# A change to a kernel

A Trainium2 kernel in Tile. Each change is traced through the code before it is run; then its result is given, and at the end why.

## The inputs

From the reference program:

~~~python
D_MODEL = 1024
BATCH = 1
SEQ = 1024
DEPTH = 2
DEC_BATCH = 8
DEC_SEQ = 4
PAST_LEN = 8192
PAGE_SIZE = 128
N_EVEN = (DEPTH + 1) // 2
N_ODD = DEPTH // 2
A_WIDTH = D_MODEL // 2
A_GROUP = 16
A_GROUPS = A_WIDTH // A_GROUP
A_STATE = 64
S5_MIN_STEP = 1e-3
S5_MAX_STEP = 1e-1
B_WIDTH = D_MODEL // 2
B_EXPAND = 128
B_HEADS = B_WIDTH // B_EXPAND
B_KDIM = B_EXPAND
B_VDIM = B_WIDTH // B_HEADS
B_CHUNK = 16
EVEN_SPLITS = tuple(int(s) for s in np.cumsum([A_WIDTH, A_WIDTH, B_WIDTH, B_WIDTH, B_WIDTH]))
EVEN_IN = 2 * A_WIDTH + 4 * B_WIDTH
C_HEAD = 64
C_HEADS = D_MODEL // C_HEAD
C_DECAY_LORA = max(32, int(round(1.8 * D_MODEL ** 0.5 / 32)) * 32)
C_AAA_LORA = max(32, int(round(1.8 * D_MODEL ** 0.5 / 32)) * 32)
C_MV_LORA = max(32, int(round(1.3 * D_MODEL ** 0.5 / 32)) * 32)
C_GATE_LORA = max(32, int(round(0.6 * D_MODEL ** 0.8 / 32)) * 32)
C_VRES_LAYERS = max(N_ODD - 1, 0)
DECAY_SCALE = math.exp(-0.5)
RMS_EPS = 1e-6
GN_EPS = 64e-5
~~~

The reference program's inputs, by name, type and shape:

~~~text
x_prompt: float32 [1, 1024, 1024]
x_sample: float32 [8, 4, 1024]
state_ssm_re: float32 [1, 8, 32, 64]
state_ssm_im: float32 [1, 8, 32, 64]
state_hgrn: float32 [1, 8, 4, 128, 128]
state_wkv: float32 [1, 8, 16, 64, 64]
state_shift: float32 [1, 8, 1024]
norm_w: float32 [2, 1024]
final_norm_w: float32 [1024]
even_w_in: float32 [1, 1024, 3072]
even_w_out: float32 [1, 1024, 1024]
ssm_lambda_re: float32 [1, 32, 64]
ssm_lambda_im: float32 [1, 32, 64]
ssm_log_step: float32 [1, 32]
ssm_b_re: float32 [1, 32, 64, 16]
ssm_b_im: float32 [1, 32, 64, 16]
ssm_c_re: float32 [1, 32, 16, 64]
ssm_c_im: float32 [1, 32, 16, 64]
ssm_d: float32 [1, 32, 16]
ssm_glu_w: float32 [1, 512, 512]
ssm_glu_b: float32 [1, 512]
hgrn_lower_bounds: float32 [1, 512]
hgrn_norm_w: float32 [1, 128]
rw_mix: float32 [1, 6, 1024]
rw_w_rkvz: float32 [1, 4, 1024, 1024]
rw_w0: float32 [1, 1024]
rw_w1: float32 [1, 1024, 64]
rw_w2: float32 [1, 64, 1024]
rw_a0: float32 [1, 1024]
rw_a1: float32 [1, 1024, 64]
rw_a2: float32 [1, 64, 1024]
rw_v0: float32 [0, 1024]
rw_v1: float32 [0, 1024, 32]
rw_v2: float32 [0, 32, 1024]
rw_g1: float32 [1, 1024, 160]
rw_g2: float32 [1, 160, 1024]
rw_k_k: float32 [1, 1024]
rw_k_a: float32 [1, 1024]
rw_r_k: float32 [1, 16, 64]
rw_ln_w: float32 [1, 1024]
rw_ln_b: float32 [1, 1024]
rw_w_o: float32 [1, 1024, 1024]
~~~

## The kernel

This version passes the check below. Parts that the changes do not touch are left out, as marked.

~~~python
import math
from contextlib import ExitStack, contextmanager
import concourse.bass as bass
import concourse.tile as tile
from concourse import mybir
from concourse.masks import make_identity
F32 = mybir.dt.float32
F32R = mybir.dt.float32r
U32 = mybir.dt.uint32
I32 = mybir.dt.int32
AF = mybir.ActivationFunctionType
ALU = mybir.AluOpType
PSUM = bass.MemoryType.PSUM
D = 1024
SEQ = 1024
NB, NS = 8, 4
NT = SEQ + NB * NS
KT = D // 128
CH = 352
NCH = 3
# ... lines 21 to 23 left out
class Builder:
    def __init__(self, tc, I, O, dbg=None):
        self.tc, self.nc, self.I, self.O = tc, tc.nc, I, O
# ... lines 27 to 35 left out
    def dma(self, out, in_):
        self.nc.sync.dma_start(out, in_)
    def evac(self, out, in_, cols, bias_to=None):
        ca, cd = 110 + 0.83 * cols, 80 + 1.04 * cols
        if bias_to == "act" or (bias_to is None and self.load["act"] + ca <= self.load["dve"] + cd):
            self.load["act"] += ca
            return self.nc.scalar.activation(out, in_, AF.Copy)
        self.load["dve"] += cd
        return self.nc.vector.tensor_copy(out, in_)
# ... lines 45 to 69 left out
    def constants(self):
        nc, cp = self.nc, self.cp
        self.ident = cp.tile([128, 128], F32, name="ident")
# ... lines 73 to 92 left out
        ps = self.pp.tile([128, 128], F32, tag="x", name="bc", bufs=6)
# ... lines 94 to 96 left out
        nc, I = self.nc, self.I
# ... lines 98 to 128 left out
    def proj_in(self, xh, xl, order):
        nc = self.nc
        W = self.I["even_w_in"][0]
# ... lines 132 to 157 left out
    def s5_params(self, keep, sp):
        nc, I = self.nc, self.I
        T = lambda name, *sh: sp.tile([128, *sh], F32, name=name)
# ... lines 161 to 174 left out
        V, G = nc.vector, nc.gpsimd
        V.tensor_scalar(out=lr, in0=lr, scalar1=-1e-4, scalar2=None, op0=ALU.min)
        ls = T("ls", 32)
        self.dma(ls[:1], I["ssm_log_step"])
        ps = self.pp.tile([128, 32], F32, tag="x", name="lps", bufs=6)
# ... lines 180 to 203 left out
        V.tensor_tensor(out=lrs, in0=lr, in1=step, op=ALU.mult)
        V.tensor_tensor(out=ang, in0=li, in1=step, op=ALU.mult)
# ... lines 206 to 208 left out
        V.tensor_scalar(out=lrs, in0=lrs, scalar1=8.0, scalar2=None, op0=ALU.mult)
        exp(self.mag8, lrs)
        rounded(rn, ang, 1.0 / (2 * math.pi))
        c1, c2 = 6.28125, 0.0019350051879882812
        minus_multiples(r, rn, ang, (c1, c2, 2 * math.pi - c1 - c2))
        V.tensor_scalar(out=r, in0=r, scalar1=3.1415925, scalar2=-3.1415925, op0=ALU.min, op1=ALU.max)
        sn, hs, cs = T("sn", 32), T("hs", 32), T("cs", 32)
        nc.scalar.activation(sn, r, AF.Sin)
        nc.scalar.activation(hs, r, AF.Sin, scale=0.5)
        V.tensor_tensor(out=cs, in0=hs, in1=hs, op=ALU.mult)
        V.tensor_scalar(out=cs, in0=cs, scalar1=-2.0, scalar2=1.0, op0=ALU.mult, op1=ALU.add)
# ... lines 220 to 233 left out
        V.tensor_tensor(out=pr[:, :, 1], in0=mag, in1=cs, op=ALU.mult)
        V.tensor_tensor(out=pi[:, :, 1], in0=mag, in1=sn, op=ALU.mult)
# ... lines 236 to 242 left out
        V.tensor_tensor(out=den, in0=lr, in1=lr, op=ALU.mult)
        V.tensor_tensor(out=nr, in0=li, in1=li, op=ALU.mult)
        V.tensor_tensor(out=den, in0=den, in1=nr, op=ALU.add)
        V.reciprocal(out=den, in_=den)
        V.tensor_scalar(out=nr, in0=pr[:, :, 1], scalar1=1.0, scalar2=None, op0=ALU.subtract)
        nli = T("nli", 32)
        V.tensor_scalar(out=nli, in0=li, scalar1=-1.0, scalar2=None, op0=ALU.mult)
        cmul(V, cr, ci, (nr, pi[:, :, 1]), (lr, nli))
        V.tensor_tensor(out=cr, in0=cr, in1=den, op=ALU.mult)
        V.tensor_tensor(out=ci, in0=ci, in1=den, op=ALU.mult)
# ... lines 253 to 259 left out
        V.tensor_scalar(out=self.xi, in0=self.xi, scalar1=sgn, scalar2=-1.0, op0=ALU.mult, op1=ALU.mult)
        self.gr, self.gi = K("gr", 32, 9), K("gi", 32, 9)
        V.tensor_scalar(out=self.gr, in0=pr, scalar1=sgn, scalar2=None, op0=ALU.mult)
        V.tensor_scalar(out=self.gi, in0=pi, scalar1=-1.0, scalar2=None, op0=ALU.mult)
        self.a4r, self.a4i = K("a4r", 32), K("a4i", 32)
        V.tensor_copy(self.a4r, pr[:, :, 4])
        V.tensor_scalar(out=self.a4i, in0=pi[:, :, 4], scalar1=sgn, scalar2=-1.0, op0=ALU.mult, op1=ALU.mult)
        V.tensor_scalar(out=sn, in0=sn, scalar1=sgn, scalar2=None, op0=ALU.mult)
# ... lines 268 to 300 left out
        for t, (x, y) in ((self.h0, ("re", "im")), (self.h0s, ("im", "re"))):
            for q in range(2):
                st = sp.tile([128, 128], F32, tag="st", name="st", bufs=2)
# ... lines 304 to 311 left out
    def s5_quarter(self, sp, m):
        nc, I = self.nc, self.I
        V, G = nc.vector, nc.gpsimd
        g0 = 8 * m
        gs = slice(g0, g0 + 8)
        T = lambda name, *sh, bufs=1, dt=F32: sp.tile([128, *sh], dt, tag=name, name=name, bufs=bufs)
# ... lines 318 to 354 left out
        V.tensor_tensor(out=dd[:16], in0=self.ident[:16, :16].unsqueeze(1).broadcast_to([16, 8, 16]),
                        in1=self.dT[:16, gs].unsqueeze(2).broadcast_to([16, 8, 16]), op=ALU.mult)
        V.tensor_tensor(out=KK[:16, :, 0:16], in0=KK[:16, :, 0:16], in1=dd[:16], op=ALU.add)
# ... lines 358 to 384 left out
        f2 = lambda t: t[:].rearrange("p g c -> p (g c)")
        G.tensor_tensor(out=r1, in0=r1, in1=r2, op=ALU.add)
        Ht = T("Ht", 8, 128)
        V.tensor_tensor_scan(out=f2(Ht), data0=f2(dec), data1=f2(r1), initial=0.0, op0=ALU.mult, op1=ALU.add)
        m1, m2, ms = T("r1", 8, 128), T("r2", 8, 128), T("tb", 8, 128)
        G.tensor_tensor(out=m2, in0=Ht, in1=sinn, op=ALU.mult)
        V.tensor_tensor(out=m1, in0=Ht, in1=cosn, op=ALU.mult)
# ... lines 392 to 396 left out
        V.tensor_tensor(out=HP[:, :, 1:128], in0=m1[:, :, 0:127], in1=ms[:, :, 0:127], op=ALU.add)
        V.tensor_tensor(out=self.fin[:, gs].unsqueeze(2), in0=m1[:, :, 127:128], in1=ms[:, :, 127:128], op=ALU.add)
        sf, sg = self.sfin[:, :, gs], T("sg", NB, 8)
        bc = lambda t: t[:, gs].unsqueeze(1).broadcast_to([128, NB, 8])
        V.tensor_tensor(out=sf, in0=self.h0[:, :, gs], in1=bc(self.a4r), op=ALU.mult)
        V.tensor_tensor(out=sg, in0=self.h0s[:, :, gs], in1=bc(self.a4i), op=ALU.mult)
        V.tensor_tensor(out=sf, in0=sf, in1=sg, op=ALU.add)
        V.tensor_tensor(out=sf, in0=sf, in1=sinc[:].rearrange("p g b -> p b g"), op=ALU.add)
# ... lines 405 to 415 left out
    def s5_finish(self, sp):
        nc, O = self.nc, self.O
        ps = self.pp.tile([128, 128], F32, tag="x", name="fps", bufs=6)
        nc.tensor.transpose(ps[:32], self.fin, self.ident)
        ft = sp.tile([128, 128], F32, tag="st", name="st", bufs=2)
# ... lines 421 to 426 left out
            ft = sp.tile([128, 128], F32, tag="st", name="st", bufs=2)
# ... lines 428 to 431 left out
        nc, G, V = self.nc, self.nc.gpsimd, self.nc.vector
        K = lambda name, *sh, dt=F32: kp.tile([128, *sh], dt, name=name)
        f = K("cauf", 128)
        G.affine_select(out=f, in_=self.ones, pattern=[[1, 128]], compare_op=ALU.is_ge, fill=0.0, base=0,
                        channel_multiplier=-1)
# ... lines 437 to 439 left out
        G.affine_select(out=self.bm[:32], in_=self.ones[:32, :NB], pattern=[[-NS, NB]], compare_op=ALU.is_ge, fill=0.0,
                        base=0, channel_multiplier=1)
        G.affine_select(out=self.bm[:32], in_=self.bm[:32], pattern=[[NS, NB]], compare_op=ALU.is_ge, fill=0.0,
                        base=NS - 1, channel_multiplier=-1)
        g = K("cbf", 32)
        V.tensor_tensor(out=g[:32].rearrange("p (b t) -> p b t", t=NS),
                        in0=f[:32, 0:32].rearrange("p (b t) -> p b t", t=NS),
                        in1=self.bm[:32].unsqueeze(2).broadcast_to([32, NB, NS]), op=ALU.mult)
# ... lines 448 to 459 left out
    def hgrn_head(self, sp, h):
        nc, I, O, pp = self.nc, self.I, self.O, self.pp
        V, G, A = nc.vector, nc.gpsimd, nc.scalar
        T = lambda name, *sh, bufs=1, dt=F32: sp.tile([128, *sh], dt, tag=name, name=name, bufs=bufs)
        PS = lambda *sh: pp.tile([128, *sh], F32, tag="x", name="hp", bufs=6)
# ... lines 465 to 467 left out
        S0 = T("hS0", NB, 128)
# ... lines 469 to 471 left out
        A.activation(lf, lf, AF.Exp, scale=-1.0)
        A.activation(lf, lf, AF.Ln, bias=self.one)
        V.scalar_tensor_tensor(out=lf, in0=f, scalar=0.0, in1=lf, op0=ALU.min, op1=ALU.subtract)
        b = T("hb", NT)
        V.tensor_tensor_scan(out=b, data0=self.rs, data1=lf, initial=0.0, op0=ALU.mult, op1=ALU.add)
        G.tensor_tensor(out=f, in0=lf, in1=f, op=ALU.subtract)
# ... lines 478 to 491 left out
        V.tensor_tensor(out=dl, in0=b3[:, :, 127:128], in1=b3[:, :, 111:112], op=ALU.subtract)
        V.tensor_copy(wq[:, 0], r4[:, 0])
        V.tensor_tensor(out=wq[:, 1:8], in0=r4[:, 1:8], in1=dl[:, 0:7].broadcast_to([128, 7, 4]), op=ALU.add)
# ... lines 495 to 498 left out
        V.tensor_tensor(out=v33(b), in0=v33(b), in1=rr[:].unsqueeze(2).broadcast_to([128, 33, 32]), op=ALU.subtract)
# ... lines 500 to 528 left out
        for c in range(2):
# ... lines 530 to 537 left out
            for i in range(4):
                m, cs = 32 * (i + 1), slice(32 * i, 32 * i + 32)
# ... lines 540 to 545 left out
        St = None
        for c in range(2):
            po = PS(4, 128)
            for j in range(4):
# ... lines 550 to 555 left out
                Sn = T("hS", 128, bufs=2)
# ... lines 557 to 560 left out
                St = Sn
# ... lines 562 to 567 left out
        for s in range(NB):
            cs = slice(SEQ + NS * s, SEQ + NS * s + NS)
# ... lines 570 to 584 left out
        for c in range(NCH):
            cs = slice(CH * c, CH * c + CH)
# ... lines 587 to 623 left out
    def proj_out(self, sp, W, src, res, out_d, name):
# ... lines 625 to 631 left out
        for m in range(KT):
# ... lines 633 to 635 left out
            self.dense(w, xh, xl, lambda ps, c0, n: V.tensor_tensor(
                out=r[:, c0:c0 + n], in0=r[:, c0:c0 + n], in1=ps, op=ALU.add))
            self.dma(out_d[m], r)
            self.dump(name, r, m)
    def col_rstd(self, sp, acc, rbc):
        nc = self.nc
        ss = sp.tile([128, 9], F32, tag="ss", name="ss", bufs=1)
        for i in range(9):
            n = 128 if i < 8 else 32
            c0 = 128 * i
            ps = self.pp.tile([128, 1], F32, tag="x", name="nps", bufs=6)
# ... lines 647 to 650 left out
    def norm1(self, kp, sp):
        nc, V, G, A = self.nc, self.nc.vector, self.nc.gpsimd, self.nc.scalar
        acc = sp.tile([128, NT], F32, name="acc")
        hs = []
        for k in range(KT):
            h = sp.tile([128, NT], F32, tag="h1t", name="h1t", bufs=8)
            self.dma(h, self.h1_d[k])
            hs.append(h)
            sq = sp.tile([128, NT], F32, tag="sq", name="sq", bufs=2)
            A.activation(sq, h, AF.Square)
            if k == 0:
                V.tensor_copy(acc, sq)
            else:
                V.tensor_tensor(out=acc, in0=acc, in1=sq, op=ALU.add)
# ... lines 665 to 668 left out
        for k in range(KT):
            x = kp.tile([128, NT], F32, tag="xn1", name="xn1", bufs=8)
            V.scalar_tensor_tensor(out=x, in0=hs[k], scalar=self.nw1[:, k:k + 1], in1=rbc, op0=ALU.mult, op1=ALU.mult)
            self.xn.append(x)
            self.dump("xn1", x, k)
            G.tensor_copy(last[:, k, 0:1], x[:, SEQ - 1:SEQ])
            G.tensor_copy(last[:, k, 1:9].unsqueeze(2), x[:, SEQ:NT].rearrange("p (b t) -> p b t", t=NS)[:, :, NS - 1:NS])
        lo = sp.tile([128, KT, 128], F32, name="lo")
        for q in range(2):
            ps = self.pp.tile([128, 4, 128], F32, tag="x", name="lps", bufs=6)
            for j in range(4):
                nc.tensor.transpose(ps[:9, j], last[:, 4 * q + j], self.ident)
            self.evac(lo[:9, 4 * q:4 * q + 4], ps[:9], 512)
        lf = lo[:].rearrange("p k f -> p (k f)")
        self.dma(self.O["p_shift"][0], lf[0:1])
        self.dma(self.O["s_shift"][0], lf[1:9])
        sl = sp.tile([128, D], F32, name="sl")
        self.dma(sl[:8], self.I["state_shift"][0])
        self.sh = kp.tile([128, KT, NB], F32, name="sh")
        ps = self.pp.tile([128, KT, NB], F32, tag="x", name="sps", bufs=6)
        for k in range(KT):
            nc.tensor.transpose(ps[:, k], sl[:8, 128 * k:128 * k + 128], self.ident[:8, :8])
        self.evac(self.sh, ps, KT * NB)
    def shifted(self, sp, k):
        V, G = self.nc.vector, self.nc.gpsimd
# ... lines 694 to 698 left out
        G.tensor_tensor(out=fst(d), in0=self.sh[:, k].unsqueeze(2), in1=fst(x), op=ALU.subtract)
        return d
    def mixed(self, sp, m):
        xs = []
        for k in range(KT):
            d = self.shifted(sp, k)
            x = d
            self.nc.vector.scalar_tensor_tensor(out=x, in0=d, scalar=self.mix[:, m * KT + k:m * KT + k + 1],
                                                in1=self.xn[k], op0=ALU.mult, op1=ALU.add)
            xs.append(x)
            yield x
    def split_mixed(self, sp, m):
        xh, xl = [], []
        for k, x in enumerate(self.mixed(sp, m)):
# ... lines 713 to 715 left out
            xh.append(a)
            xl.append(b)
        return xh, xl
    def proj1(self, sp):
        nc, I, V, G, A, tc = self.nc, self.I, self.nc.vector, self.nc.gpsimd, self.nc.scalar, self.tc
        def evt(name="ev"):
            return self.ev.tile([128, NT], F32, tag="ev", name=name, bufs=3)
        def cut(t, n=128):
# ... lines 724 to 727 left out
        def second(parts):
# ... lines 729 to 731 left out
            for src, r0, j in parts:
                rs = slice(r0, r0 + src.shape[0])
# ... lines 734 to 739 left out
        def product(ps, w, x, c0, first, last):
            (wh, wl), (xh, xl) = w, x
            cs = slice(c0, c0 + CH)
            nc.tensor.matmul(ps, wh, xh[:, cs], start=first, stop=False)
            nc.tensor.matmul(ps, wh, xl[:, cs], start=False, stop=False)
            nc.tensor.matmul(ps, wl, xh[:, cs], start=False, stop=last)
        hp = tc.high_priority
        lo = evt("lora")
        for nm, m, r0 in (("w", 1, 0), ("a", 4, 64)):
# ... lines 749 to 751 left out
            self.dense(w, xh, xl, (lambda ps, c0, n: A.activation(lo[0:64, c0:c0 + n], ps[:64], AF.Tanh)) if nm == "w" else
                       (lambda ps, c0, n: A.activation(lo[64:128, c0:c0 + n], ps[:64], AF.Copy)), m=64)
        wa = cut(lo)
        for m in range(KT):
            ms = slice(128 * m, 128 * m + 128)
            wh, wl = second([(I["rw_w2"][0, :, ms], 0, 0), (I["rw_a2"][0, :, ms], 64, 0)])
            for r0, bias, dst, name in ((0, self.w0, self.sw_d, "sw"), (64, self.a0, self.a_d, "aa")):
                rs, ev = slice(r0, r0 + 64), evt()
                for c in range(NCH):
                    ps = self.pp.tile([128, CH], F32, tag="d", name="dps", bufs=2)
                    product(ps, (wh[rs, 0], wl[rs, 0]), (wa[0][rs], wa[1][rs]), c * CH, True, True)
                    A.activation(ev[:, c * CH:c * CH + CH], ps, AF.Sigmoid, bias=bias[:, m:m + 1])
                self.dma(dst[m], ev)
                self.dump(name, ev, m)
        for j, m, dst, name in ((1, 2, self.k_d, "k"), (0, 0, self.r_d, "r"), (2, 3, self.v_d, "v"), (3, 5, self.z_d, "z")):
            with hp():
                xh, xl = self.split_mixed(sp, m)
            for t in range(KT):
# ... lines 770 to 772 left out
                self.dense(w, xh, xl, (lambda ps, c0, n: A.activation(ev[:, c0:c0 + n], ps, AF.Silu)) if name == "z" else
                           (lambda ps, c0, n: self.evac(ev[:, c0:c0 + n], ps, n)))
                self.dma(dst[t], ev)
                self.dump(name, ev, t)
                if name == "r":
                    self.rwkv_pre(self.prep, t)
        gs = []
        for c0, n in ((0, 128), (128, 32)):
# ... lines 781 to 783 left out
            self.dense(w, xh, xl, lambda ps, q0, q: A.activation(t[:n, q0:q0 + q], ps[:n], AF.Sigmoid), m=n)
            gs.append(cut(t, n))
        for m in range(KT):
            ms = slice(128 * m, 128 * m + 128)
# ... lines 788 to 790 left out
            for c in range(NCH):
                cs = slice(c * CH, c * CH + CH)
                ps = self.pp.tile([128, CH], F32, tag="d", name="dps", bufs=2)
                product(ps, (wh[:, 0], wl[:, 0]), gs[0], c * CH, True, False)
                product(ps, (wh[:32, 1], wl[:32, 1]), [x[:32] for x in gs[1]], c * CH, False, True)
                V.tensor_tensor(out=ev[:, cs], in0=ev[:, cs], in1=ps, op=ALU.mult)
            self.dma(self.g_d[m], ev)
            self.dump("g", ev, m)
    def rwkv_constants(self, kp):
        nc, G, V, I = self.nc, self.nc.gpsimd, self.nc.vector, self.I
        K = lambda name, *sh, dt=F32: kp.tile([128, *sh], dt, name=name)
# ... lines 802 to 810 left out
        V.tensor_scalar(out=self.omka, in0=vec["k_a"], scalar1=-1.0, scalar2=1.0, op0=ALU.mult, op1=ALU.add)
        self.rwv = vec
# ... lines 813 to 817 left out
        self.cm = K("cm", 2, 64)
        for r in (0, 64):
            for j in range(2):
                G.affine_select(out=self.cm[r:r + 64, j], in_=self.ones[r:r + 64, 0:64], pattern=[[1, 64]],
# ... lines 822 to 824 left out
        for r in (0, 32, 64, 96):
# ... lines 826 to 829 left out
            for j in range(2):
# ... lines 831 to 833 left out
                V.tensor_tensor(out=o.rearrange("p (b t) -> p b t", t=NS), in0=o.rearrange("p (b t) -> p b t", t=NS),
                                in1=self.bm2[r:r + 32].unsqueeze(2).broadcast_to([32, NB, NS]), op=ALU.mult)
# ... lines 836 to 842 left out
        self.SM = [K(f"SM{i}", 5, 32) for i in range(KT)]
        self.PC = [K(f"PC{i}", 24) for i in range(KT)]
    def rwkv_pre(self, sp, p):
        nc, I, O, pp = self.nc, self.I, self.O, self.pp
        V, G, A = nc.vector, nc.gpsimd, nc.scalar
        T = lambda name, *sh, bufs=1, dt=F32: sp.tile([128, *sh], dt, tag=name, name=name, bufs=bufs)
        PS = lambda *sh: pp.tile([128, *sh], F32, tag="x", name="pre", bufs=6)
        c1 = lambda t: t[:, p:p + 1]
        W = self.rwv
        SM, PC = self.SM[p], self.PC[p]
        for hf in range(2):
            c0, n = (0, 512) if hf == 0 else (512, 544)
            gs = slice(c0, c0 + n)
# ... lines 856 to 858 left out
            ZR, BK = T("ZR", 8, 2, 64, bufs=2), T("BK", 8, 2, 64, bufs=2)
            t1, t2, t3, t4 = (T(f"e{i}", 544)[:, :n] for i in range(4))
            A.activation(t1, k, AF.Copy, scale=c1(W["k_k"]))
            A.activation(t2, t1, AF.Square)
            for c in range(0, n, n // 2):
                cs = slice(c, c + n // 2)
                ps = PS(n // 2)
                nc.tensor.matmul(ps, self.blk, t2[:, cs], start=True, stop=True)
                V.tensor_scalar(out=t2[:, cs], in0=ps, scalar1=1e-24, scalar2=None, op0=ALU.max)
            A.activation(t2, t2, AF.Ln, scale=4294967296.0)
            A.activation(t2, t2, AF.Exp, scale=-0.5, bias=self.lnb)
            V.tensor_tensor(out=t1, in0=t1, in1=t2, op=ALU.mult)
            V.tensor_tensor_scan(out=t3, data0=self.rs1[:, gs], data1=sw, initial=0.0, op0=ALU.mult, op1=ALU.add)
            G.tensor_tensor(out=t4, in0=t3, in1=sw, op=ALU.subtract)
            P = sw
            A.activation(P, t3, AF.Exp, scale=-CDEC)
            A.activation(t3, t3, AF.Exp, scale=CDEC)
            A.activation(t4, t4, AF.Exp, scale=-CDEC)
            pr = lambda t: t[:, 0:512].rearrange("p (n c) -> p n c", c=64)
            G.tensor_copy(PC[:, 8 * hf:8 * hf + 8].unsqueeze(2), pr(P)[:, :, 63:64])
            if hf:
                G.tensor_copy(PC[:, 16:24].unsqueeze(2), P[:, 512:544].rearrange("p (b t) -> p b t", t=NS)[:, :, NS - 1:NS])
            def both(e, x, y, main, j):
                e.tensor_tensor(out=main, in0=pr(x), in1=pr(y), op=ALU.mult)
                if hf:
                    e.tensor_tensor(out=SM[:, j], in0=x[:, 512:544], in1=y[:, 512:544], op=ALU.mult)
            both(V, t1, t4, ZR[:, :, 0], 0)
            G.tensor_tensor(out=t1, in0=t1, in1=a, op=ALU.mult)
            both(V, t1, t3, BK[:, :, 0], 3)
            A.activation(a, a, AF.Identity, scale=c1(W["k_a"]), bias=c1(self.omka))
            V.tensor_tensor(out=k, in0=k, in1=a, op=ALU.mult)
            both(V, k, t3, BK[:, :, 1], 4)
            both(V, r, P, ZR[:, :, 1], 1)
            V.scalar_tensor_tensor(out=r, in0=r, scalar=c1(W["r_k"]), in1=k, op0=ALU.mult, op1=ALU.mult)
            self.dma(self.rk_d[p][:, gs], r)
            self.dma(self.zr_d[p][:, 8 * hf:8 * hf + 8], ZR)
            self.dma(self.bk_d[p][:, 8 * hf:8 * hf + 8], BK)
            ps = PS(8, 64)
            for c in range(8):
                for h in range(2):
                    hr = slice(64 * h, 64 * h + 64)
                    nc.tensor.matmul(ps[hr, c], BK[hr, c, 0], ZR[hr, c, 0], start=True, stop=True)
            Nt = T("Nt", 8, 64, bufs=2)
            V.tensor_tensor(out=Nt, in0=ps, in1=self.cm[:, 0].unsqueeze(1).broadcast_to([128, 8, 64]), op=ALU.mult)
            self.dma(self.n_d[p][:, 8 * hf:8 * hf + 8], Nt)
        N, X, tm = T("sN", 32, 32), T("sX", 32, 32), T("sT", 272)
        for hf in range(2):
            for h in range(2):
                q, o = 32 * hf + 16 * h, 32 * hf
                self.dma(N[q:q + 16], self.n_d[p][64 * h + o:64 * h + o + 32, :, o:o + 32].rearrange("s c t -> c s t"))
        E = V if p in self.sub_dve else G
        G.memset(X[:64], 0.0)
        G.memset(X[:64].rearrange("p s t -> p (s t)")[:, 0:1024:33], 1.0)
        for j in range(31):
            n = 31 - j
            w = tm[:64, 0:(j + 1) * n].rearrange("p (s t) -> p s t", t=n)
            E.tensor_tensor(out=w, in0=X[:64, 0:j + 1, j:j + 1].broadcast_to([64, j + 1, n]),
                            in1=N[:64, j, j + 1:32].unsqueeze(1).broadcast_to([64, j + 1, n]), op=ALU.mult)
            E.tensor_tensor(out=X[:64, 0:j + 1, j + 1:32], in0=X[:64, 0:j + 1, j + 1:32], in1=w, op=ALU.subtract)
        self.dma(self.x_d[p], X[:64])
# ... lines 919 to 995 stand in the diff
            A.activation(L[0:64, c, 0:64], px[0:64, 1], AF.Copy, scale=-1.0)
# ... lines 997 to 1059 stand in the diff
        self.dma(self.pc_d[p].rearrange("h b k -> b h k"), pr[:NB].rearrange("p (h k) -> p h k", h=2))
        PB = T("PB", NB, 64)
        for h in range(2):
# ... lines 1063 to 1085 stand in the diff
        G.memset(L, 0.0)
        for h in range(2):
# ... lines 1088 to 1117 stand in the diff
        hs = []
        for k in range(KT):
            h = sp.tile([128, NT], F32, tag="h2t", name="h2t", bufs=8)
            self.dma(h, self.h2_d[k])
            sq = sp.tile([128, NT], F32, tag="sq", name="sq", bufs=2)
            A.activation(sq, h, AF.Square)
            if k == 0:
                V.tensor_copy(acc, sq)
            else:
                V.tensor_tensor(out=acc, in0=acc, in1=sq, op=ALU.add)
            V.tensor_scalar(out=h, in0=h, scalar1=self.fw[:, k:k + 1], scalar2=None, op0=ALU.mult)
            hs.append(h)
        ss = sp.tile([128, 9], F32, name="ss")
        for i in range(9):
            n = 128 if i < 8 else 32
            c0 = 128 * i
            ps = self.pp.tile([128, 1], F32, tag="x", name="nps", bufs=6)
# ... lines 1135 to 1138 left out
            for q in range(2):
                ps = self.pp.tile([128, 512], F32, tag="x", name="yps", bufs=6)
                for j in range(4):
                    nc.tensor.transpose(ps[:n, 128 * j:128 * j + 128], hs[4 * q + j][:, c0:c0 + n], self.ident)
                if q:
                    A.activation(o[:n, 512:1024], ps[:n], AF.Copy, scale=ss[:n, i:i + 1])
                else:
                    V.tensor_scalar(out=o[:n, 0:512], in0=ps[:n], scalar1=ss[:n, i:i + 1], scalar2=None, op0=ALU.mult)
            self.dma(self.O["y_prompt"][0, c0:c0 + 128] if i < 8 else self.O["y_sample"].rearrange("b t d -> (b t) d"), o[:n])
    def build(self):
# ... lines 1149 to 1159 left out
        self.x_d = [dt(f"xd{m}", [64, 32, 32]) for m in range(KT)]
        self.xn_d = [dt(f"xnd{m}", [32, 32, 32]) for m in range(KT)]
# ... lines 1162 to 1164 left out
        self.zr_d = [dt(f"zrd{m}", [128, 16, 2, 64]) for m in range(KT)]
        self.bk_d = [dt(f"bkd{m}", [128, 16, 2, 64]) for m in range(KT)]
        self.rk_d = [dt(f"rkd{m}", [128, NT]) for m in range(KT)]
        with tc.tile_pool(name="cst", bufs=1) as self.cp, tc.tile_pool(name="sm", bufs=1) as self.sm:
            self.constants()
            self.nw0, self.nw1 = self.vec(I["norm_w"][0], "nw0"), self.vec(I["norm_w"][1], "nw1")
            self.mix = self.vec(I["rw_mix"][0].rearrange("m f -> (m f)"), "mix")
            self.w0, self.a0 = self.vec(I["rw_w0"][0], "w0"), self.vec(I["rw_a0"][0], "a0")
            self.fw = self.vec(I["final_norm_w"], "fw")
            self.glub = self.vec(I["ssm_glu_b"][0], "glub")
            with self.dense_pools("a"):
                self.layer0()
            with tc.tile_pool(name="rwk", bufs=1) as rk:
                with self.dense_pools("b"):
# ... lines 1179 to 1189 stand in the diff
                with tc.tile_pool(name="fin", bufs=1) as sp:
                    self.final(sp)
    @contextmanager
    def dense_pools(self, n):
        with ExitStack() as st:
            P = lambda name, **kw: st.enter_context(self.tc.tile_pool(name=name + n, bufs=1, **kw))
            self.pp, self.wp, self.ev, self.xx = P("ps", space=PSUM), P("wp"), P("ev"), P("xx")
            yield
    def layer0(self):
        tc, I = self.tc, self.I
        with tc.tile_pool(name="x0", bufs=1) as xp:
            xh, xl = self.load_x(xp)
        self.proj_in(xh, xl, range(4))
        with tc.tile_pool(name="s5k", bufs=1) as kp:
# ... lines 1204 to 1210 left out
        with tc.tile_pool(name="hgk", bufs=1) as kp, tc.tile_pool(name="hg", bufs=1) as sp:
# ... lines 1212 to 1218 left out
    def layer1_in(self):
        tc = self.tc
        with tc.tile_pool(name="l1", bufs=1) as kp:
            with tc.tile_pool(name="l1n", bufs=1) as sp:
                self.norm1(kp, sp)
            with tc.tile_pool(name="l1p", bufs=1) as sp, tc.tile_pool(name="pre", bufs=1) as self.prep:
# ... lines 1225 to 1233 left out
def kernel(**inputs):
    import numpy as np
    from concourse import bacc
    from concourse.bass_utils import run_bass_kernel_spmd
    nc = bacc.Bacc("TRN2", target_bir_lowering=False, num_devices=1)
    arrays, I, O = {}, {}, {}
    for name in _INS:
        a = np.ascontiguousarray(inputs[name])
        arrays[f"in_{name}"] = a
        I[name] = nc.dram_tensor(f"in_{name}", a.shape, mybir.dt.from_np(a.dtype), kind="ExternalInput").ap()
    for name, shape in _OUTS.items():
        O[name] = nc.dram_tensor(f"out_{name}", shape, F32, kind="ExternalOutput").ap()
    with tile.TileContext(nc) as tc:
        Builder(tc, I, O).build()
    r = run_bass_kernel_spmd(nc, [arrays], core_ids=[0])
    return tuple(r.results[0][f"out_{name}"] for name in _OUTS)
~~~

## The check

Each version is built for the chip and then run in the instruction-level simulator with its race detector on. The run must end, and the outputs must be finite and agree with the reference within bounds. A version can fail by a data race, a semaphore race, a deadlock, NaN or inf, wrong values, a read of memory that it has not written, or a refusal by the build. The simulator fills memory that was never written with NaN and refuses most reads of bytes that still belong to an earlier tile. Tile gives a tile its slot at its first write; tiles of one tag take their slots in the order in which the code first writes them, while other ready work may be reordered; a deadlock over slots is found when the kernel is built. The race detector takes semaphore waits and drains, with what follows from them, as order. Queue order serves between TensorE's matmuls and transposes, except in the row-tile case below; on another engine it does not order a compute instruction's write after an earlier compute instruction's read, whatever the distance. It also counts as data races, when nothing orders them, two engines on one PSUM bank and 32-partition quadrant, reads included; two matmuls from different row tiles of one tiling mode into one bank and quadrant; and two Pool instructions in which different Q7 cores both read or both write the same 16 partitions, the cores being counted from each operand's start partition. A wait on an engine's compute instruction covers its earlier compute instructions. Most reads of SBUF or PSUM bytes last written under another tensor's name are refused, padding included.

## Change 1, to the kernel above

~~~diff
--- before.py
+++ after.py
@@ -919,77 +919,124 @@
         Xn = T("sN", 32, 32)
         A.activation(Xn[:32], X[:32].rearrange("q s t -> q t s"), AF.Copy)
         self.dma(self.xn_d[p], Xn[:32])
-    def rwkv_chain(self, sp, p):
+    def rwkv_run(self, sp):
+        self.DT = [sp.tile([128, 8, 64], F32, name=f"DT{i}") for i in range(6)]
+        for t in self.DT:
+            self.nc.gpsimd.memset(t, 0.0)
+        st = [dict() for _ in range(KT)]
+        prep = [self.rwkv_prep(sp, p, st[p]) for p in range(KT)]
+        chain = [self.rwkv_chain(sp, p, st[p]) for p in range(KT)]
+        tail = [self.rwkv_tail(sp, p, st[p]) for p in range(KT)]
+        def advance(g, n):
+            for _ in range(n):
+                if next(g, self) is self:
+                    return
+        for slot in range(-10, 8 * KT + 22):
+            for p in range(KT):
+                if 0 <= slot - 8 * p < 16:
+                    advance(prep[p], 100)
+                    advance(chain[p], 1)
+            for p in range(KT):
+                if slot - 8 * p >= 16:
+                    advance(tail[p], 2)
+            for p in range(KT):
+                if -9 <= slot - 8 * p < 0:
+                    advance(prep[p], 2)
+        for g in tail:
+            advance(g, 100)
+    def rwkv_prep(self, sp, p, st):
         nc, I, O, pp = self.nc, self.I, self.O, self.pp
         V, G, A = nc.vector, nc.gpsimd, nc.scalar
         T = lambda name, *sh, bufs=1, dt=F32: sp.tile([128, *sh], dt, tag=name, name=name, bufs=bufs)
-        PS = lambda tag, *sh, bufs=2: pp.tile([128, *sh], F32, tag=tag, name=tag, bufs=bufs)
-        c1 = lambda t: t[:, p:p + 1]
-        W, SM, PC = self.rwv, self.SM[p], self.PC[p]
-        ZR, BK, v = T("ZR", 16, 2, 64, bufs=2), T("BK", 16, 2, 64, bufs=2), T("v", NT, bufs=2)
-        self.dma(ZR, self.zr_d[p])
-        self.dma(BK, self.bk_d[p])
+        PS = lambda *sh: pp.tile([128, *sh], F32, tag="m", name="m", bufs=2)
+        SM = self.SM[p]
+        f2 = lambda t: t.rearrange("p a s -> p (a s)")
+        st["v"] = v = T("v", NT, bufs=3)
         self.dma(v, self.v_d[p])
         self.dma(SM[:, 2], self.v_d[p][:, SEQ:NT])
-        DT, DA = self.DT[p % len(self.DT)], T("DA", 32, 32)
+        DA = T("DA", 32, 32)
+        self.dma(DA[:32], self.xn_d[p].rearrange("q t s -> t q s"))
+        for n in ("ZR", "M", "BT", "L", "DT"):
+            st[n] = []
         for hf in range(2):
-            for h in range(2):
-                o = 64 * h + 32 * hf
-                self.dma(DT[o:o + 32, :, 32 * hf:32 * hf + 32],
-                         self.x_d[p][32 * hf + 16 * h:32 * hf + 16 * h + 16].rearrange("c s t -> s c t"))
-        self.dma(DA[:32], self.xn_d[p].rearrange("q t s -> t q s"))
-        M, BT, L = T("M", 16, 2, 2, 64, bufs=2), T("BT", 16, 128, bufs=2), T("L", 16, 128, bufs=2)
-        G.memset(L[0:64], 0.0)
-        f2 = lambda t: t.rearrange("p a s -> p (a s)")
-        for q4 in range(4):
-            pm = [PS("m", 4, 128) for h in range(2)]
-            pt = PS("m", 4, 128)
-            cs = slice(4 * q4, 4 * q4 + 4)
+            cs = slice(8 * hf, 8 * hf + 8)
+            ZR, BK = T("ZR", 8, 2, 64, bufs=5), T("BK", 8, 2, 64, bufs=2)
+            self.dma(ZR, self.zr_d[p][:, cs])
+            self.dma(BK, self.bk_d[p][:, cs])
+            DT = self.DT[(2 * p + hf) % len(self.DT)]
+            for i in range(2):
+                for h in range(2):
+                    q = 32 * i + 16 * h + 8 * hf
+                    o = 64 * h + 32 * i
+                    self.dma(DT[o:o + 32, :, 32 * i:32 * i + 32], self.x_d[p][q:q + 8].rearrange("c s t -> s c t"))
+            M, BT, L = T("M", 8, 2, 2, 64, bufs=5), T("BT", 8, 128, bufs=5), T("L", 8, 128, bufs=5)
+            G.memset(L[0:64], 0.0)
+            for n, t in (("ZR", ZR), ("M", M), ("BT", BT), ("L", L), ("DT", DT)):
+                st[n].append(t)
+            yield
+            for q4 in range(2):
+                pm = [PS(4, 128) for h in range(2)]
+                c4 = slice(4 * q4, 4 * q4 + 4)
+                for j in range(4):
+                    for h in range(2):
+                        hr = slice(64 * h, 64 * h + 64)
+                        nc.tensor.matmul(pm[h][:, j], f2(BK[hr, 4 * q4 + j]), f2(ZR[hr, 4 * q4 + j]), start=True, stop=True)
+                for h in range(2):
+                    V.tensor_tensor(out=M[:, c4, h].rearrange("p c a t -> p c (a t)"), in0=pm[h],
+                                    in1=f2(self.cm[:]).unsqueeze(1).broadcast_to([128, 4, 128]), op=ALU.mult)
+                yield
+                pt = PS(4, 128)
+                for j in range(4):
+                    nc.tensor.transpose(pt[:, j], f2(BK[:, 4 * q4 + j]), self.ident)
+                self.evac(BT[:, c4], pt, 512)
+                yield
+            pt = PS(4, 128)
             for j in range(4):
-                c = 4 * q4 + j
-                for h in range(2):
-                    hr = slice(64 * h, 64 * h + 64)
-                    nc.tensor.matmul(pm[h][:, j], f2(BK[hr, c]), f2(ZR[hr, c]), start=True, stop=True)
-                nc.tensor.transpose(pt[:, j], f2(BK[:, c]), self.ident)
-            for h in range(2):
-                V.tensor_tensor(out=M[:, cs, h].rearrange("p c a t -> p c (a t)"), in0=pm[h],
-                                in1=f2(self.cm[:]).unsqueeze(1).broadcast_to([128, 4, 128]), op=ALU.mult)
-            self.evac(BT[:, cs], pt, 512)
-        for q8 in range(2):
-            pt = PS("m", 4, 128)
-            for j in range(4):
-                t0 = 512 * q8 + 128 * j
+                t0 = 512 * hf + 128 * j
                 nc.tensor.transpose(pt[:, j], v[:, t0:t0 + 128], self.ident)
             for j in range(2):
-                self.evac(L[64:128, 8 * q8 + j:8 * q8 + 8:2], pt[64 * j:64 * j + 64], 512)
-        Y1 = T("Y1", 16, 32)
-        ps = PS("m", 16, 32)
-        for h in range(2):
-            for c in range(16):
-                nc.tensor.matmul(ps[64 * h + 32:64 * h + 64, c], M[0:32, c, h, 0, 32:64], DA[0:32, 16 * h + c], start=True, stop=True)
-        for h in range(2):
-            self.evac(Y1[64 * h + 32:64 * h + 64], ps[64 * h + 32:64 * h + 64], 512)
-        ps = PS("m", 16, 32)
-        for h in range(2):
-            o = 64 * h
-            for c in range(16):
-                nc.tensor.matmul(ps[o:o + 32, c], Y1[o + 32:o + 64, c], DT[o + 32:o + 64, c, 32:64], start=True, stop=True)
-        for h in range(2):
-            o = 64 * h
-            A.activation(DT[o:o + 32, :, 32:64], ps[o:o + 32], AF.Copy, scale=-1.0)
-        y = T("y", NT, bufs=2)
+                self.evac(L[64:128, j:8:2], pt[64 * j:64 * j + 64], 512)
+            yield
+            Y1 = T("Y1", 8, 32)
+            ps = PS(8, 32)
+            for h in range(2):
+                o = 64 * h + 32
+                for c in range(8):
+                    nc.tensor.matmul(ps[o:o + 32, c], M[0:32, c, h, 0, 32:64], DA[0:32, 16 * h + 8 * hf + c], start=True, stop=True)
+            for h in range(2):
+                self.evac(Y1[64 * h + 32:64 * h + 64], ps[64 * h + 32:64 * h + 64], 256)
+            yield
+            ps = PS(8, 32)
+            for h in range(2):
+                o = 64 * h
+                for c in range(8):
+                    nc.tensor.matmul(ps[o:o + 32, c], Y1[o + 32:o + 64, c], DT[o + 32:o + 64, c, 32:64], start=True, stop=True)
+            for h in range(2):
+                o = 64 * h
+                A.activation(DT[o:o + 32, :, 32:64], ps[o:o + 32], AF.Copy, scale=-1.0)
+            yield
+    def rwkv_chain(self, sp, p, st):
+        nc, pp = self.nc, self.pp
+        V, G, A = nc.vector, nc.gpsimd, nc.scalar
+        w = p % 2
+        T = lambda name, *sh, bufs: sp.tile([128, *sh], F32, tag=f"{name}{w}", name=f"{name}{w}", bufs=bufs)
+        PS = lambda tag, *sh, bufs: pp.tile([128, *sh], F32, tag=f"{tag}{w}", name=f"{tag}{w}", bufs=bufs)
+        PC = self.PC[p]
+        st["y"] = y = sp.tile([128, NT], F32, tag="y", name="y", bufs=3)
         S = None
         hrs = [slice(64 * h, 64 * h + 64) for h in range(2)]
-        for c in range(16):
-            px, pus = PS(f"x{p % 2}", 3, 64, bufs=2), PS(f"u{p % 2}", 2, 64, bufs=1)
+        for cc in range(16):
+            c = cc % 8
+            ZR, M, BT, L, DT = (st[n][cc // 8] for n in ("ZR", "M", "BT", "L", "DT"))
+            px, pus = PS("x", 3, 64, bufs=2), PS("u", 2, 64, bufs=1)
             for h in range(2):
-                nc.tensor.matmul(px[hrs[h], 0], M[:, c, h, 0], L[:, c, hrs[h]], start=True, stop=c == 0)
-            if c:
+                nc.tensor.matmul(px[hrs[h], 0], M[:, c, h, 0], L[:, c, hrs[h]], start=True, stop=cc == 0)
+            if cc:
                 for h in range(2):
                     nc.tensor.matmul(px[hrs[h], 0], ZR[hrs[h], c, 0], S[hrs[h]], start=False, stop=True)
-                SP = T(f"SP{p % 2}", 64, bufs=2)
-                G.tensor_scalar(out=SP, in0=S, scalar1=PC[:, c:c + 1], scalar2=None, op0=ALU.mult)
-            x = T(f"x{p % 2}", 64, bufs=2)
+                SP = T("SP", 64, bufs=2)
+                G.tensor_scalar(out=SP, in0=S, scalar1=PC[:, cc:cc + 1], scalar2=None, op0=ALU.mult)
+            x = T("xs", 64, bufs=2)
             V.tensor_copy(x, px[:, 0])
             nc.tensor.matmul(px[0:64, 1], DT[0:64, c], x[0:64], start=True, stop=True)
             nc.tensor.matmul(pus[64:128, 0], DT[64:128, c], x[64:128], start=True, stop=True)
@@ -997,63 +1044,74 @@
             V.tensor_scalar(out=L[0:64, c, 64:128], in0=pus[64:128, 0], scalar1=-1.0, scalar2=None, op0=ALU.mult)
             for h in range(2):
                 nc.tensor.matmul(pus[hrs[h], 1], BT[:, c, hrs[h]], L[:, c, hrs[h]], start=True, stop=True)
-            Sn = T(f"St{p % 2}", 64, bufs=3)
-            if c:
-                V.scalar_tensor_tensor(out=Sn, in0=pus[:, 1], scalar=PC[:, c:c + 1], in1=SP, op0=ALU.mult, op1=ALU.add)
+            Sn = T("St", 64, bufs=3)
+            if cc:
+                V.scalar_tensor_tensor(out=Sn, in0=pus[:, 1], scalar=PC[:, cc:cc + 1], in1=SP, op0=ALU.mult, op1=ALU.add)
             else:
-                V.tensor_scalar(out=Sn, in0=pus[:, 1], scalar1=PC[:, c:c + 1], scalar2=None, op0=ALU.mult)
-            if c:
+                V.tensor_scalar(out=Sn, in0=pus[:, 1], scalar1=PC[:, cc:cc + 1], scalar2=None, op0=ALU.mult)
+            if cc:
                 for h in range(2):
                     nc.tensor.matmul(px[hrs[h], 2], S[hrs[h]], ZR[hrs[h], c, 1], start=True, stop=False)
             for h in range(2):
-                nc.tensor.matmul(px[hrs[h], 2], L[:, c, hrs[h]], M[:, c, h, 1], start=c == 0, stop=True)
-            A.activation(y[:, 64 * c:64 * c + 64], px[:, 2], AF.Copy)
+                nc.tensor.matmul(px[hrs[h], 2], L[:, c, hrs[h]], M[:, c, h, 1], start=cc == 0, stop=True)
+            A.activation(y[:, 64 * cc:64 * cc + 64], px[:, 2], AF.Copy)
             S = Sn
-        pt = PS("m", 128)
-        nc.tensor.transpose(pt[:64], S, self.ident)
+            st["S"] = S
+            yield
+    def rwkv_tail(self, sp, p, st):
+        nc, I, O, pp = self.nc, self.I, self.O, self.pp
+        V, G, A = nc.vector, nc.gpsimd, nc.scalar
+        T = lambda name, *sh, bufs=1: sp.tile([128, *sh], F32, tag=name, name=name, bufs=bufs)
+        PS = lambda *sh: pp.tile([128, *sh], F32, tag="m", name="m", bufs=2)
+        c1 = lambda t: t[:, p:p + 1]
+        W, y, v = self.rwv, st["y"], st["v"]
+        pt = PS(128)
+        nc.tensor.transpose(pt[:64], st["S"], self.ident)
         fs = T("fs", 128)
         self.evac(fs[:64], pt[:64], 128)
         self.dma(O["p_wkv"][0, 0, 2 * p:2 * p + 2].rearrange("h v k -> v h k"), fs[:64].rearrange("p (h k) -> p h k", h=2))
-        self.rwkv_sample(sp, p, SM, PC, y)
+        yield
+        yield from self.rwkv_sample(sp, p, self.SM[p], self.PC[p], y)
         self.dump("y_rw", y, p)
         g, bon, sq = T("pg", NT), T("pb", NT), T("pq", NT)
         self.dma(g, self.g_d[p])
         self.dma(bon, self.rk_d[p])
-        for c in range(NCH):
-            cs = slice(CH * c, CH * c + CH)
-            ps = PS("m", CH)
+        cut = [slice(CH * c, CH * c + CH) for c in range(NCH)]
+        for cs in cut:
+            ps = PS(CH)
             nc.tensor.matmul(ps, self.blk, bon[:, cs], start=True, stop=True)
             V.tensor_tensor(out=v[:, cs], in0=v[:, cs], in1=ps, op=ALU.mult)
-        for c in range(NCH):
-            cs = slice(CH * c, CH * c + CH)
-            ps = PS("m", CH)
+        yield
+        for cs in cut:
+            ps = PS(CH)
             nc.tensor.matmul(ps, self.blkm, y[:, cs], start=True, stop=True)
             V.tensor_tensor(out=y[:, cs], in0=y[:, cs], in1=ps, op=ALU.subtract)
         A.activation(sq, y, AF.Square)
+        yield
         rst = T("pb", NT)
-        for c in range(NCH):
-            cs = slice(CH * c, CH * c + CH)
-            ps = PS("m", CH)
+        for cs in cut:
+            ps = PS(CH)
             nc.tensor.matmul(ps, self.blkm, sq[:, cs], start=True, stop=True)
             A.activation(rst[:, cs], ps, AF.Ln, bias=self.gneps)
         A.activation(rst, rst, AF.Exp, scale=-0.5)
+        yield
         V.scalar_tensor_tensor(out=y, in0=y, scalar=c1(W["ln_w"]), in1=rst, op0=ALU.mult, op1=ALU.mult)
         V.scalar_tensor_tensor(out=y, in0=y, scalar=c1(W["ln_b"]), in1=v, op0=ALU.add, op1=ALU.add)
-        V.tensor_tensor(out=y, in0=y, in1=g, op=ALU.mult)
+        G.tensor_tensor(out=y, in0=y, in1=g, op=ALU.mult)
         self.dma(self.o_d[p], y)
         self.dump("out1", y, p)
     def rwkv_sample(self, sp, p, SM, PC, y):
         nc, I, O, pp = self.nc, self.I, self.O, self.pp
         V, G, A = nc.vector, nc.gpsimd, nc.scalar
         T = lambda name, *sh, bufs=1, dt=F32: sp.tile([128, *sh], dt, tag=name, name=name, bufs=bufs)
-        PS = lambda tag, *sh, bufs=2: pp.tile([128, *sh], F32, tag=tag, name=tag, bufs=bufs)
+        PS = lambda *sh: pp.tile([128, *sh], F32, tag="m", name="m", bufs=2)
         hrs = [slice(64 * h, 64 * h + 64) for h in range(2)]
         st = I["state_wkv"][0, :, 2 * p:2 * p + 2]
         S0, Sk = T("S0", NB, 64), T("S0k", NB, 128)
         self.dma(S0, st.rearrange("b h v k -> (h v) b k"))
         for h in range(2):
             self.dma(Sk[:64, :, hrs[h]], st[:, h].rearrange("b v k -> v b k"))
-        pt = PS("m", 128)
+        pt = PS(128)
         nc.tensor.transpose(pt[:NB], PC[:, 16:24], self.ident)
         pr = T("pr", 128)
         self.evac(pr[:NB], pt[:NB], 128)
@@ -1063,23 +1121,26 @@
             src = self.pc_d[p][h]
             self.dma(PB[hrs[h]], bass.AP(tensor=src.tensor, offset=src.offset, ap=[[0, 64], [1, NB * 64]]))
         S0T = T("S0T", NB, 64)
-        ps = PS("m", NB, 64)
+        ps = PS(NB, 64)
         for b in range(NB):
             nc.tensor.transpose(ps[:, b], Sk[:64, b], self.ident[:64, :64])
         self.evac(S0T, ps, 512)
-        ps = PS("m", 2, 32)
+        yield
+        ps = PS(2, 32)
         for h in range(2):
             for b in range(NB):
                 ts = slice(NS * b, NS * b + NS)
                 nc.tensor.matmul(ps[hrs[h], :, ts], S0T[hrs[h], b], SM[hrs[h], 0:2, ts], start=True, stop=True)
         ZS = T("ZS", 64)
         self.evac(ZS, ps[:].rearrange("p a t -> p (a t)"), 64)
-        ps = PS("m", 2, 32)
+        yield
+        ps = PS(2, 32)
         for h in range(2):
             nc.tensor.matmul(ps[hrs[h]], SM[hrs[h], 3:5].rearrange("p a s -> p (a s)"), SM[hrs[h], 0:2], start=True, stop=True)
         Ms = T("Ms", 2, 32)
         V.tensor_tensor(out=Ms, in0=ps, in1=self.cms, op=ALU.mult)
-        pt = PS("m", 2, 128)
+        yield
+        pt = PS(2, 128)
         nc.tensor.transpose(pt[:64, 0], SM[:, 3:5].rearrange("p a s -> p (a s)"), self.ident)
         nc.tensor.transpose(pt[:32, 1], SM[:, 2], self.ident)
         L, BKm = T("Ls", 128), T("BKm", NB, 64)
@@ -1088,30 +1149,35 @@
             V.tensor_copy(L[64 * h + 32:64 * h + 64, hrs[h]], pt[:32, 1, hrs[h]])
             V.tensor_tensor(out=BKm[hrs[h]], in0=pt[:64, 0, hrs[h]].unsqueeze(1).broadcast_to([64, NB, 64]),
                             in1=self.bm2[:64].unsqueeze(2).broadcast_to([64, NB, 64]), op=ALU.mult)
-        ps = PS("m", 64)
+        yield
+        ps = PS(64)
         for h in range(2):
             nc.tensor.matmul(ps[hrs[h]], Ms[hrs[h]].rearrange("p a t -> p (a t)"), L[hrs[h], hrs[h]], start=True, stop=False)
             nc.tensor.matmul(ps[hrs[h]], ZS[hrs[h]], self.ident[hrs[h], hrs[h]], start=False, stop=True)
         x = T("xs", 64)
         self.evac(x, ps, 64)
+        yield
         u = x
         for i in range(NS - 1):
-            ps = PS("m", 64)
+            ps = PS(64)
             for h in range(2):
                 nc.tensor.matmul(ps[hrs[h]], Ms[64 * h:64 * h + 32].rearrange("p a t -> p (a t)"), u[64 * h:64 * h + 32],
                                  start=True, stop=True)
             u = T("us", 64, bufs=2)
             V.tensor_tensor(out=u, in0=x, in1=ps, op=ALU.subtract)
+            yield
         for h in range(2):
             G.tensor_scalar(out=L[64 * h:64 * h + 32, hrs[h]], in0=u[64 * h:64 * h + 32], scalar1=-1.0, scalar2=None, op0=ALU.mult)
-        ps = PS("m", 32)
+        yield
+        ps = PS(32)
         nc.tensor.matmul(ps, L, Ms[:, 1], start=True, stop=True)
         V.tensor_tensor(out=y[:, SEQ:NT], in0=ZS[:, 32:64], in1=ps, op=ALU.add)
-        ps = PS("m", NB, 64)
+        ps = PS(NB, 64)
         nc.tensor.matmul(ps, L, BKm, start=True, stop=True)
         V.tensor_tensor(out=S0, in0=S0, in1=ps, op=ALU.add)
         G.tensor_tensor(out=S0, in0=S0, in1=PB, op=ALU.mult)
         self.dma(O["s_wkv"][0, :, 2 * p:2 * p + 2].rearrange("b h v k -> (h v) b k"), S0)
+        yield
     def final(self, sp):
         nc, V, G, A = self.nc, self.nc.vector, self.nc.gpsimd, self.nc.scalar
         acc = sp.tile([128, NT], F32, name="acc")
@@ -1179,11 +1245,7 @@
                     self.rwkv_constants(rk)
                     self.layer1_in()
                 with tc.tile_pool(name="rw", bufs=1) as sp, tc.tile_pool(name="rwps", bufs=1, space=PSUM) as self.pp:
-                    self.DT = [sp.tile([128, 16, 64], F32, name=f"DT{i}") for i in range(2)]
-                    for t in self.DT:
-                        nc.gpsimd.memset(t, 0.0)
-                    for p in range(KT):
-                        self.rwkv_chain(sp, p)
+                    self.rwkv_run(sp)
             with self.dense_pools("c"):
                 with tc.tile_pool(name="po2", bufs=1) as sp:
                     self.proj_out(sp, I["rw_w_o"][0], self.o_d, self.h1_d, self.h2_d, "h2")
~~~

### Trace

Step 1. The hunks in order.
- Hunk 1 adds `rwkv_run`, which has six fixed DT tiles, three lists of generators and a slot loop over `range(-10, 86)`.
- Hunk 1 also splits the old chain into `rwkv_prep` and `rwkv_chain`. Prep uses PSUM tag `m` (2 bufs); SBUF tags v (3), ZR, M, BT and L (5 each), BK (2), and DA and Y1 (1). Chain uses tags `x0/x1`, `u0/u1`, `xs`, `SP`, `St` and y (3).
- Hunk 2 renames the chunk index to `cc`, with `c = cc % 8` inside a half, adds `rwkv_tail`, and moves the last product by g to Pool.
- Hunks 3 to 5 make `rwkv_sample` a generator; its PSUM tiles stay on tag `m`.
- Hunk 6 replaces the loop over p by `self.rwkv_run(sp)`.

Step 2. How many advances does each generator need? In prep, one half yields once after the loads, twice per q4 (two q4), once after the v transposes, once after Y1 and once after DT. That is 1+4+1+1+1 = 8, so 16 per head pair. The window `-9 <= slot - 8 * p < 0` has 9 slots of 2 advances, 18 in all, so prep ends before its chain starts. The chain yields 16 times over slots 8p to 8p+15. The tail yields 1, then sample 10 (S0T, ZS, Ms, BKm, x, three in the loop, after the L write, end), then 3. That makes 15 advances, on slots 8p+16 to 8p+23. For p=7 the last is slot 79, inside the loop.

Step 3. Are names ready before use? `st["ZR"]` and the other lists get half 1 at prep advance 9, which is slot 8p-5, and the chain starts at 8p. The tail body first runs at slot 8p+16, and `st["y"]` and `st["S"]` are set by then. `next(g, self) is self` ends an exhausted generator without error, since the yields give None. These close.

Step 4. Do five bufs suffice for ZR, M, BT and L? Tile number 2p (half 0) is first written at slot 8p-9 and takes the place of number 2p-5, half 1 of pair p-3. That tile's last reader is chain p-3 at cc=15, slot 8(p-3)+15 = 8p-9. Inside a slot the chain advance precedes the prep advance, so the reader comes earlier in the code. Number 2p+1, at slot 8p-5, replaces half 0 of p-2, last read at slot 8p-9. Both halves fit, the first with nothing to spare.

Step 5. DT is six tiles by `(2 * p + hf) % len(self.DT)`, the same distance 6, so reuse comes after the last read in code order. Prep rewrites the two diagonal 32-blocks and `DT[o:o + 32, :, 32:64]`; the remaining corner keeps the memset zero. Indices: `q = 32 * i + 16 * h + 8 * hf`, eight rows, matches chunk 8*hf+c of head h, and DA uses `16 * h + 8 * hf + c`. The values agree with the removed code.

Step 6. PSUM: x0 and x1 have 2 bufs each, u0 and u1 have 1 each, m has 2. The total is 8 banks of 8. `PS(8, 32)` is 1 KiB and `PS(4, 128)` is 2 KiB, each within a bank.

Step 7. y has 3 bufs. y(p+3) is first written in chain slot 8p+24, and the tail of p ends at 8p+23. It fits.

Step 8. v has 3 bufs. Is that enough for its longer life? It is written in prep by `self.dma(v, self.v_d[p])` at slot 8p-9, and read in the tail by `V.tensor_tensor(out=v[:, cs], in0=v[:, cs], in1=ps, op=ALU.mult)` and by the `ln_b` line. Tail advance 1 ends after fs, advances 2 to 11 end in sample, and advance 12 runs the `self.blk` loop, at slot 8p+16+5 = 8p+21. The `ln_b` read is at advance 15, slot 8p+23. The first write of v(p+3) stands at slot 8(p+3)-9 = 8p+15. With real numbers: v(0), v(1) and v(2) are written at slots -9, -1 and 7; v(3) is written at slot 15, and v(0) is still read at slots 21 and 23. Four live tiles therefore meet three bufs.

Step 9. Does this only delay, since other ready work may be reordered? The v(3) load may wait aside, provided tail 0 can reach slot 23 without it. Prep 3 runs advances 1 and 2 at slot 15 (loads, pm), 3 and 4 at slot 16 (pt, pm), and 5 and 6 at slot 17. Advance 6 contains `pt = PS(4, 128)` and `nc.tensor.transpose(pt[:, j], v[:, t0:t0 + 128], self.ident)`. That is the first write of an `m` tile, and it reads v(3). Tail 0 takes its remaining `m` tiles later in the code: at slot 18 and onwards in sample, and at slot 21 `ps = PS(CH)` for the `self.blk` product with v(0).

Step 10. Close the cycle. Tiles of tag `m` are first written in code order. So the slot-21 `m` tile of tail 0 waits for the slot-17 `m` tile of prep 3. That tile waits for the transpose, which needs the v(3) load. The load needs the slot of v(0), whose release needs every access to v(0), among them the slot-21 product, whose `ps` is the waiting `m` tile. The chain closes on itself. Could another buffer become free for v(3)? v(1) and v(2) are read by tails 1 and 2, at slots 29 and 37, which take still later `m` tiles. Nothing breaks the cycle, whatever the priorities, and it is a cycle over slots, found while the kernel is built.

Step 11. The remaining places. `G.tensor_tensor(out=y, in0=y, in1=g, op=ALU.mult)` has SBUF operands only, legal on Pool; the Trainium skill bars Pool from PSUM alone here. `rst = T("pb", NT)` reuses the slot of bon, whose matmuls stand before it in the code. The chain's `xs0/xs1` are other tags than sample's `xs`. The largest SBUF items are M 40 KiB, ZR, BT and L 20 KiB each, DT 12 KiB, v and y about 12.4 KiB each; the constants in left-out lines keep the total from being formed. Line 996 is unchanged. No other fault appears.

Step 12. Weighing. The only fault found is v: three bufs, while the life from slot 8p-9 to 8p+23 needs four. Tied through the ordered tag `m`, it gives a cycle at p=0 with prep 3, certain on every schedule, and met at the build before any instruction is simulated. A space refusal remains a small alternative. The forecast is a deadlock.

Verdict before the run: it deadlocks (chance of passing: 4 in 100).

### Result

The version deadlocked.

~~~text
DeadlockException: Deadlock detected!
Tile Ls_13780 (needed by I-13782, InstMemset from kernel.py::1147) is waiting for a slot of tag 'Ls' (without tag= or offset=, a tile's tag is its name) of pool 'rw' (bufs=1); all of that tag's slots are held by Ls_13090.
Tile v_12841 (needed by I-12842, InstDMACopy from kernel.py::37) is waiting for a slot of tag 'v' (without tag= or offset=, a tile's tag is its name) of pool 'rw' (bufs=3); all of that tag's slots are held by v_11720, v_11913, v_12285.
Tile S0_13606 (needed by I-13608, InstDMACopy from kernel.py::37) is waiting for a slot of tag 'S0' (without tag= or offset=, a tile's tag is its name) of pool 'rw' (bufs=1); all of that tag's slots are held by S0_12916.
Tile pg_14038 (needed by I-14041, InstDMACopy from kernel.py::37) is waiting for a slot of tag 'pg' (without tag= or offset=, a tile's tag is its name) of pool 'rw' (bufs=1); all of that tag's slots are held by pg_13348.
Tile DA_13534 (needed by I-13535, InstDMACopy from kernel.py::37) is waiting for a slot of tag 'DA' (without tag= or offset=, a tile's tag is its name) of pool 'rw' (bufs=1); all of that tag's slots are held by DA_12844.
Tile BK_13890 (needed by I-13892, InstDMACopy from kernel.py::37) is waiting for a slot of tag 'BK' (without tag= or offset=, a tile's tag is its name) of pool 'rw' (bufs=2); all of that tag's slots are held by BK_13200, BK_13537.
Tile S0k_14297 (needed by I-14299, InstDMACopy from kernel.py::37) is waiting for a slot of tag 'S0k' (without tag= or offset=, a tile's tag is its name) of pool 'rw' (bufs=1); all of that tag's slots are held by S0k_13607.
Tile L_14589 (needed by I-14590, InstMemset from kernel.py::973) is waiting for a slot of tag 'L' (without tag= or offset=, a tile's tag is its name) of pool 'rw' (bufs=5); all of that tag's slots are held by L_12856, L_13209, L_13546, L_13899, L_14236.
[cut]
~~~

## Trying a fix

Step 8 found this fault, and steps 9 and 10 close its cycle. The message, cut at its end, shows tag 'v' (bufs=3) held by v_11720, v_11913 and v_12285 while v_12841 waits. A repair can supply a fourth slot.

~~~diff
--- before.py
+++ after.py
@@ -952,5 +952,5 @@
         SM = self.SM[p]
         f2 = lambda t: t.rearrange("p a s -> p (a s)")
-        st["v"] = v = T("v", NT, bufs=3)
+        st["v"] = v = T("v", NT, bufs=4)
         self.dma(v, self.v_d[p])
         self.dma(SM[:, 2], self.v_d[p][:, SEQ:NT])
~~~

With four slots, v(p+4) is first written at slot 8p+23, where the tail loop stands before the prep loop, so the last read of v(p) comes first, with nothing to spare. The other tags also fit in code order. The patch adds 4224 bytes per partition. The printed tiles of pool rw then come to roughly 185 KiB of about 208; left-out constants likely fit beside them. Space is the main risk, with a race hidden by the deadlock behind it. Chance of passing: 83 in 100.

The patched version passed the check.

The run confirms that a fourth v slot ends the deadlock and that the space sufficed, with y left at three buffers; the patched version was not run on a chip. The patch cures the fault for the check and keeps every part of the change and its overlap. It gives up 4224 bytes per partition. Another place would be the tail: it could load v again under a tag of its own.

## Why change 1 failed

The rule comes from the check's text: tiles of one tag are first written in code order, and other ready work may be reordered, so a starved load need not stall until an ordered tile depends on it. That the tag `m` supplies this link is traced in the code; the printed part of the message does not show it. Before the change, v had two buffers, and each pair's code was finished before the next pair's began.

On a chip. The build stops while the instructions are being ordered, so no program exists and nothing reaches a chip.

The trace in hindsight. The trace's forecast was right, and steps 8 to 10 decided it; their numbers hold when recounted.

Step 1 is false in its numbering of the hunks, which does not touch the forecast: the diff has five hunks, not six. The index `cc` enters already in hunk 1, `rwkv_sample` is changed in hunks 2 to 4, and hunk 5 replaces the loop over p.

Step 5 calls DT's distance of 6 "the same", but the distance in step 4 is 5. The 6 is right for DT, and its reuse still comes after the last read in code order.

Step 7 is borne out as well: the patched version passed with three buffers for y. Step 11 says that left-out lines keep the space total from being formed; the patched version holds one more v and passed, so the space sufficed.

To carry over. When a loop over items becomes interleaved generators, count for each tag the slot of first write and of last read, and compare the overlap with bufs. A short tag deadlocks if, for instance, a tile of another shared tag has a first write that needs the waiting tile, and stands in code order before a tile of that tag that each holder needs for its last read. A short tag that closes no cycle of any kind only delays.
